# A change to a kernel

A Trainium2 kernel in raw Bass. Each change is traced through the code before it is run; then its result is given, and at the end why.

## The inputs

From the reference program:

~~~python
D_MODEL = 1024
BATCH = 1
SEQ = 256
DEPTH = 2
N_A_LAYERS = DEPTH // 2
N_B_LAYERS = DEPTH - N_A_LAYERS
POOL_WINDOWS = (2, 4, 8, 16)
N_POOL_GROUPS = len(POOL_WINDOWS)
POOL_GROUP = D_MODEL // N_POOL_GROUPS
HEAD_DIM = 128
N_HEADS = D_MODEL // HEAD_DIM
MOBA_BLOCK = 256
MOBA_TOPK = 3
Q_CHUNK = 64
D_FF = ((8 * D_MODEL // 3 + 255) // 256) * 256
ROPE_THETA = 10000.0
EPS = 1e-6
N_SUBLAYERS = 3
N_MOD = 3 * N_SUBLAYERS
MACARON_WEIGHT = 0.5
DEPTH_2 = 1
CHUNK = 64
Q_BLOCK = 128
SSM_WIDTH = 1024
SSM_GROUP = 16
SSM_GROUPS = SSM_WIDTH // SSM_GROUP
SSM_STATE = 64
DT_MIN = 1e-3
DT_MAX = 1e-1
MLA_HEADS = 16
QK_NOPE = 64
QK_ROPE = 32
V_HEAD = 64
Q_LORA = 256
KV_LORA = 256
MLA_WIDTH = MLA_HEADS * V_HEAD
ROPE_BASE = 10000.0
IN_SPLITS = (SSM_WIDTH, SSM_WIDTH, Q_LORA, KV_LORA, QK_ROPE, MLA_WIDTH, D_MODEL, D_MODEL)
IN_WIDTH = sum(IN_SPLITS)
_drawn_inputs = setup_inputs
def setup_inputs(seed=0):
    out = dict(first_inputs(seed))
    for name, value in second_inputs(seed + 1).items():
        if name != "x":
            out[name + "_2"] = value
    return out
def setup_inputs(seed=0):
    import zlib
    import numpy as np
    out = dict(_drawn_inputs(seed))
    spreads = {}
    factors = {'kv_norm': 5.585,
     'k_norm': 8.0,
     'q_norm': 8.0,
     'b_ada_2': 5.838,
     'g_pre_2': 8.0,
     'ssm_log_dt_2': 31.88,
     'ssm_a_re_2': 64.0,
     'ssm_a_im_2': 24.328,
     'ssm_b_re_2': 36.48,
     'ssm_b_im_2': 36.208,
     'ssm_c_re_2': 35.024,
     'ssm_c_im_2': 37.456,
     'b_glu_2': 64.0,
     'g_q_norm_2': 8.0,
     'g_kv_norm_2': 8.0,
     'g_post_2': 64.0}
    for name, (base, spread) in spreads.items():
        noise = np.random.default_rng([zlib.crc32(name.encode()), seed]).standard_normal(out[name].shape)
        drawn = base * np.exp(spread * noise) if base else spread * noise
        out[name] = __import__('jax').numpy.asarray(drawn.astype(out[name].dtype))
    for name, factor in factors.items():
        out[name] = (out[name] * factor).astype(out[name].dtype)
    return out
~~~

## The kernel

This version passes the check below. Parts that the changes do not touch are left out, as marked.

~~~python
from contextlib import ExitStack
import numpy as np
import concourse.bass as bass
from concourse import mybir
F32 = mybir.dt.float32
F32R = mybir.dt.float32r
I32 = mybir.dt.int32
ALU = mybir.AluOpType
ACT = mybir.ActivationFunctionType
AX = mybir.AxisListType.X
P = 128
D = 1024
KT = D // P
T = 256
FFN_TILES = 22
# ... lines 16 to 24 left out
UNIT, N_UNITS = {}, 0
for _name, _n in PHASES:
    UNIT[_name] = N_UNITS
# ... lines 28 to 36 left out
M_LAYER = [0, 88]
M_KV, M_2 = 72, 160
N_MOD = 184
# ... lines 40 to 46 stand in the diff
    OWNER += {"x": ["d", "a"], "y": ["a", "d"]}.get(_who, [_who] * 2) * (_n // 2) + [_who] * (_n % 2)
TILE_UNITS = {"pool": None, "qup": ("qup", 0, 2), "kvup": ("kvup", 0, 3)}
FINISHED, _parts = {}, 0
# ... lines 50 to 80 left out
NCH = T // STEP
CH = 8
LAGS = STEP + 1
OUT_AT = [1, 3, 6, 8, 11]
V_AT = {2: (0, 1, 2, 3), 5: (4, 5), 10: (6, 7)}
# ... lines 86 to 92 stand in the diff
    return TILE["att2+zm"] + 2 * g
LATE = (1, 2, 3)
LATE_STAGE = {1: 2, 2: 3, 3: 6}
def head_unit(f, n):
    return (UNIT["head2"] if f == 2 else FFN_BASE[f]) + n
def g_unit(f, j):
    return (head_unit(f, 0) if j < 2 else FFN_BASE[f]) + (2 * j if j < 2 else 3 * j - (2 if f in LATE else 1))
# ... lines 100 to 105 left out
def rows_before(stage):
    return KT * sum(n not in LATE_STAGE.values() for n in range(stage))
def build_program(nc, stream, gstream, c_rows_d, k_tab_d, vecs_d, cons_d, mask2_d, band_d, xin, pos_d, ssm_bw, ssm_bn, ssm_c, out):
    with ExitStack() as ctx:
        def sb(name, shape, dt=F32):
            return ctx.enter_context(nc.sbuf_tensor(name, shape, dt))
        def sem(name):
            return ctx.enter_context(nc.semaphore(name))
# ... lines 114 to 123 left out
        a_hi, a_lo = as_hi[:, :, 0:T], as_lo[:, :, 0:T]
# ... lines 125 to 133 left out
        coef = sb("coef", [P, 9, 32])
        mods = sb("mods", [P, N_MOD])
        eps_root = sb("eps_root", [P, 1])[:]
        att_s = sb("att_s", [P, 2, 16])
# ... lines 138 to 146 left out
        def region(kb, shape):
            return region_at(kb * 256, shape)
        rx = region(36, [T])
# ... lines 150 to 158 left out
        t_buf = region(56, [KT, T])
# ... lines 160 to 193 left out
            return gel_pairs[:, f // 2, 0, (f % 2) * T:(f % 2 + 1) * T]
        def gel_at(f):
            return gel_pairs[:, f // 2, 1, (f % 2) * T:(f % 2 + 1) * T]
# ... lines 197 to 209 stand in the diff
            return nc.dram_tensor(name, shape, F32, kind="Internal").ap()
        a_dram = scratch("a_dram", (32, 2 * P))
        w_dram = scratch("w_dram", (STEP - 1, KT, P, P))
# ... lines 213 to 218 stand in the diff
        used = sem("used")
        g_quarter = [[sem(f"g_quarter{i}{q}") for q in range(4)] for i in range(2)]
        g_done = sem("g_done")
# ... lines 222 to 226 left out
        c_in, mask_in, out_st = sem("c_in"), sem("mask_in"), sem("out_st")
        a_turned, a_copied, a_stored, a_in = sem("a_turned"), sem("a_copied"), sem("a_stored"), sem("a_in")
        bw_in, w_made, w_stored, ba_in = sem("bw_in"), sem("w_made"), sem("w_stored"), sem("ba_in")
        ca_done, bn_in, k_done, k_copied = sem("ca_done"), sem("bn_in"), sem("k_done"), sem("k_copied")
        k_made, k_stored, tt_clear, tt_in = sem("k_made"), sem("k_stored"), sem("tt_clear"), sem("tt_in")
        u_stored, u_in, gel_stored, gel_in = sem("u_stored"), sem("u_in"), sem("gel_stored"), sem("gel_in")
# ... lines 233 to 239 stand in the diff
        shift_cols, sq_pair, scaled_done, late_hh = sem("shift_cols"), sem("sq_pair"), sem("scaled_done"), sem("late_hh")
        shifts_out = sem("shifts_out")
# ... lines 242 to 254 left out
        af_done, ah_done, al_done = sem("af_done"), sem("ah_done"), sem("al_done")
# ... lines 256 to 259 left out
        bu_done, bu_free, zz_done = sem("bu_done"), sem("bu_free"), sem("zz_done")
        y_done, gel_done, gv_done = sem("y_done"), sem("gel_done"), sem("gv_done")
        zm_done, glm_done = sem("zm_done"), sem("glm_done")
        zero_cols = sem("zero_cols")
        fin_done = sem("fin_done")
        done_sem = {"used": used, "part": part_done}
        def wait_tile(eng, o):
            which, n = FINISHED[o]
            eng.wait_ge(done_sem[which], n)
        def wait_freed(eng, o):
            who, n = freed_count(o)
            eng.wait_ge(freed[who], n)
        def vec(name, a=0, n=1):
            return vecs[:, VEC[name] + a:VEC[name] + a + n]
        def con(name, n):
            return cons[:, CON[name]:CON[name] + n]
        ident, ones = con("ident", P), con("ones", P)
        cos1, sin1 = con("cos1", T), con("sin1", T)
        STAGE = [(M_LAYER[0], 8 + M_LAYER[0], ("norm_g", 0)), (24, 32, ("norm_g", 8)), (48, 56, ("norm_g", 16)),
                 (88, 96, ("norm_g", 24)), (M_KV, M_KV + 8, ("kv_norm", 0)), (112, 120, ("norm_g", 32)),
                 (136, 144, ("norm_g", 40)), (M_2, M_2 + 8, ("g_pre", 0))]
        N_STAGES = len(STAGE)
# ... lines 282 to 285 left out
        def load_unit(sp, u, slot, i=0):
# ... lines 287 to 289 left out
        def split_hi(act, u, i=0):
            act.wait_ge(landed[u % LAND], i * (16 * 12 // LAND) + 16 * (u // LAND + 1))
            if u >= RING:
                act.wait_ge(used, i * 12 + (u - RING + 1))
            nc.scalar.copy(w_hi[:, u % RING], land[:, u % LAND]).then_inc(hi_done, 1)
        def split_lo(dve, u, i=0):
            dve.wait_ge(hi_done, i * 12 + (u + 1))
            nc.vector.tensor_tensor(w_lo[:, u % RING], land[:, u % LAND], w_hi[:, u % RING].bitcast(F32),
                                    ALU.subtract).then_inc(lo_done, 1)
        def products(pe, outs, pairs, start=True, stop=True, **kw):
            last = None
            for n, (lh, ll, rh, rl) in enumerate(pairs):
                first, end = start and n == 0, stop and n == len(pairs) - 1
                nc.tensor.matmul(outs, lh, rh, start=first, stop=False, **kw)
                nc.tensor.matmul(outs, lh, rl, start=False, stop=False, **kw)
                last = nc.tensor.matmul(outs, ll, rh, start=False, stop=end, **kw)
            return last
        def w_tile(u, a, n):
            return w_hi[:, u % RING, a:a + n], w_lo[:, u % RING, a:a + n]
        block = ctx.enter_context(nc.Block())
        @block.sync
        def _(sp):
# ... lines 312 to 318 left out
            def units(name, n):
# ... lines 320 to 397 left out
            sp.dma_start(con("mask", 3 * P), mask2_d).then_inc(mask_in, 16)
            units("lat", 4)
            units("kr", 1)
# ... lines 401 to 404 left out
            units("u", 6)
            units("qup", 4)
# ... lines 407 to 412 stand in the diff
            sp.wait_ge(tt_clear, 1)
            k_rows = k_dram.rearrange("f (j g p) m -> g p (f j) m", j=4, g=2)
# ... lines 415 to 439 left out
            for k in range(4):
# ... lines 441 to 443 left out
                sp.wait_ge(gel_done, 2 * k + 2)
# ... lines 445 to 450 left out
                load_unit(sp, u, u % LAND)
                u += 1
# ... lines 453 to 464 stand in the diff
                if n:
                    pe.wait_ge(rt_done, n)
                for k in range(KT):
                    pe.wait_ge(sq_done, KT * n + k + 1)
                    m = nc.tensor.matmul(nrm[:, 0:T], ones, t_buf[:, k], start=(k == 0), stop=(k == KT - 1))
                m.then_inc(nrm_done, 1)
            def keep_busy(n, rows=cos1, n_out=7):
                for _ in range(n):
                    nc.tensor.matmul(yT[n_out], ones, rows, start=True, stop=True)
            def column_unit(u, o, hi, lo, split_sem=None, before=0, n_out=P):
                wait_bank(pe, o)
                pe.wait_ge(lo_done, u + 1)
                for k in range(KT):
                    if split_sem is not None:
                        pe.wait_ge(split_sem, before + k + 1)
                    pair = (*w_tile(u, k * n_out, n_out), hi[:, k], lo[:, k])
                    m = products(pe, tiles[0:n_out, o % 2, 0:T], [pair], start=(k == 0), stop=(k == KT - 1))
                m.then_inc(used, 1)
            def first_units(u, outs, hi, lo, before, fresh=(0, 1, 2), paired=True, between=None):
# ... lines 484 to 488 left out
                pe.wait_ge(lo_done, u + (2 if paired else 1))
# ... lines 490 to 493 left out
                for c in range(2 if paired else 1, 3):
                    pe.wait_ge(lo_done, u + c + 1)
# ... lines 496 to 510 left out
            def late_columns(u, o, hi, lo, sem_, before, late=1):
                early = KT - late
                for c in range(2):
                    wait_bank(pe, o + c)
                    pe.wait_ge(lo_done, u + c + 1)
                    for k in range(early):
                        if c == 0:
                            pe.wait_ge(sem_, before + k + 1)
                        products(pe, tiles[:, (o + c) % 2, 0:T], [(*w_tile(u + c, k * P, P), hi[:, k], lo[:, k])],
                                 start=(k == 0), stop=False)
                for c in range(2):
                    for k in range(early, KT):
                        if c == 0:
                            pe.wait_ge(sem_, before + k + 1)
                        m = products(pe, tiles[:, (o + c) % 2, 0:T],
                                     [(*w_tile(u + c, k * P, P), hi[:, k], lo[:, k])], start=False, stop=(k == KT - 1))
                    m.then_inc(used, 1)
# ... lines 528 to 692 left out
            for part, bank_done in enumerate((v_bank, k_bank)):
                for k in range(KT):
# ... lines 695 to 698 left out
                    for tt in range(2):
                        rows = (x_hi[:, k, tt * P:(tt + 1) * P], x_lo[:, k, tt * P:(tt + 1) * P])
# ... lines 701 to 757 left out
            def o_rows(h):
# ... lines 759 to 768 left out
                m.then_inc(used, 1)
# ... lines 770 to 794 left out
            for h in range(3, HEADS_1):
# ... lines 796 to 798 left out
                o_rows(h - 3)
                values1(h)
            for h in range(HEADS_1 - 3, HEADS_1):
                o_rows(h)
# ... lines 803 to 809 stand in the diff
                    pe.wait_ge(ca_done, STEP)
                for jj in range(4):
                    for r in range(2):
                        m = nc.tensor.matmul(acc4[32 * jj:32 * jj + 32, 3, 64 * f:64 * f + 64], bn[:, r, 4 * f + jj],
# ... lines 814 to 817 left out
            for f in range(KT):
                lag_step(f)
            first_columns(UNIT["lat"], TILE["lat"], KT * 7)
            column_unit(UNIT["lat"] + 3, TILE["lat"] + 3, x_hi, x_lo)
# ... lines 822 to 827 stand in the diff
                    m = nc.tensor.matmul(nrm[:, q * T:(q + 1) * T], ones, lat_sq[:, 2 * q + k], start=(k == 0),
                                         stop=(k == 1))
            m.then_inc(lsum_done, 1)
            for n in range(2, 6):
                column_unit(UNIT["u"] + n, TILE["u"] + n, x_hi, x_lo)
            for n in range(4):
                u = UNIT["qup"] + n
                pe.wait_ge(lo_done, u + 1)
                if n == 0:
                    pe.wait_ge(al_done, 2)
                for pair in range(2):
# ... lines 839 to 844 left out
                    m.then_inc(used if pair else part_done, 1)
            def kvup_unit(n):
                u = UNIT["kvup"] + n
                pe.wait_ge(lo_done, u + 1)
                if n == 0:
                    pe.wait_ge(al_done, 4)
# ... lines 851 to 865 left out
                m.then_inc(used, 1)
            for n in range(3):
                kvup_unit(n)
            def beside(g):
                if g < 0:
                    for n in range(2):
                        column_unit(UNIT["u2"] + n, TILE["u2"] + n, x_hi, x_lo)
# ... lines 873 to 878 stand in the diff
            def state_in(f):
                if f == 0:
# ... lines 881 to 884 left out
                for jj in range(4):
                    for r in range(2):
                        for g in range(2):
                            rows, c = slice(64 * g, 64 * g + 64), r * T + jj * NCH
# ... lines 889 to 891 left out
            def state_out(f):
                if f == 0:
                    pe.wait_ge(tt_in, 16 * 2 * STEP)
                if f % 2 == 0:
                    pe.wait_ge(zz_done, f // 2 + 1)
                if f >= 2:
                    pe.wait_ge(gel_done, f - 1)
                z = ssm_z[(f // 2) % 2]
                for jj in range(4):
                    j, jz = 4 * f + jj, 4 * (f % 2) + jj
                    for g in range(2):
                        rows = slice(64 * g, 64 * g + 64)
# ... lines 904 to 918 left out
            late_columns(UNIT["glu"], TILE["glu"], a_hi, a_lo, al_done, 12, 2)
            for n in range(2, 16):
                column_unit(UNIT["glu"] + n, TILE["glu"] + n, a_hi, a_lo)
# ... lines 922 to 935 stand in the diff
            def link(ins):
                chain[0] += 1
                ins.then_inc(act_s, 1)
                act.wait_ge(act_s, chain[0])
# ... lines 940 to 942 left out
            def squares(n, ready, last_unit=None, beside=None):
                nc.scalar.activation(eps_root, con("eps", 1), ACT.Sqrt)
                for k in range(KT):
                    ready(k)
                    nc.scalar.square(t_buf[:, k], x[:, k]).then_inc(sq_done, 1)
                    if beside is not None and k < KT - 1:
                        split_hi(act, beside + k)
                act.wait_ge(nrm_done, n + 1)
                nc.scalar.activation(rx, nrm[:, 0:T], ACT.Sqrt, bias=con("eps", 1), scale=1.0 / D).then_inc(rt_done, 1)
# ... lines 952 to 958 left out
            def norm_hi_tile(stage, k, t, hi):
                act.wait_ge(t_done, rows_before(stage) + k + 1)
                nc.scalar.activation(hi[:, k], t[:, k], ACT.Identity,
                                     bias=coef[:, stage, 8 + k:9 + k]).then_inc(xh_done, 1)
            def late_rows(f, stage, n, ready, before=None, after=None):
                nc.scalar.activation(eps_root, con("eps", 1), ACT.Sqrt)
                for k in range(KT):
                    ready(k)
                    nc.scalar.activation(late_in[f][0][:, k, 0:T], x[:, k], ACT.Identity,
                                         scale=coef[:, stage, k:k + 1]).then_inc(xh_done, 1)
# ... lines 969 to 979 stand in the diff
                    nc.scalar.activation(eps_root, con("eps", 1), ACT.Silu)
            def late_shifts(f, j, i, per, a=0, n=2):
                act.wait_ge(used, i * 3 * per + ((u_unit(f, j) if a + n > 1 else g_unit(f, j)) + 1))
                b = 2 * (j % 2) + a
                nc.scalar.copy(shift_s[:, j % 2, a:a + n], quad[:, b:b + n, T]).then_inc(shifts_out, 1)
            def late_silu(f, j, i, per):
                act.wait_ge(shifts_out, i * per + ((FFN_TILES + 1) * LATE.index(f) + j + 1))
                act.wait_ge(scaled_done, i * per + (FFN_TILES * LATE.index(f) + j + 1))
                nc.scalar.activation(gate_up[:, j % 2, 0], gate_up[:, j % 2, 0], ACT.Silu,
                                     bias=shift_s[:, j % 2, 0:1]).then_inc(silu_done, 1)
            def late_hi(f, j, i, per):
                nd = OWNER[:TILE[f"ffn{f}"]].count("d")
                act.wait_ge(freed["d"], i * per + (nd + j + 1))
                act.wait_ge(used, i * 3 * per + (FFN_BASE[f] + 3 * j) if j or per else head_unit(f, 0))
                nc.scalar.copy(h_hi[:, j % 2], gate_up[:, j % 2, 1]).then_inc(late_hh, 1)
# ... lines 995 to 1029 left out
            def key_steps(part, m):
# ... lines 1031 to 1036 left out
                elif (part, m) == (1, 0):
                    nc.scalar.activation(q_r[:, 0], q_r[:, 0], ACT.Sqrt, bias=con("eps", 1),
                                         scale=1.0 / HEAD_DIM).then_inc(k_rooted, 1)
                elif part == 1 and m >= 2 or part == 2 and m < 2:
                    act.wait_ge(k_factor, 1)
                    n = 4 * (part - 1) + m - 2
                    for c, tt, head in cols[4 * n:4 * n + 4]:
                        nc.scalar.activation(k_raw[:, tt, head], k_raw[:, tt, head], ACT.Identity,
                                             scale=q_r[:, 0, c:c + 1]).then_inc(k_scaled, 1)
# ... lines 1046 to 1067 left out
            def evacuate(o, src, dst, func=ACT.Copy, **kw):
                wait_tile(act, o)
                nc.scalar.activation(dst, src, func, **kw).then_inc(freed["a"], 1)
            def tile_of(name, n):
                return tiles[:, (TILE[name] + n) % 2, 0:T]
            def exps(n, g, ws, scale):
                sm, pt = ws[g % 2]
                act.wait_ge(mx_done, n + 1)
                for h in range(2):
                    for qt, cols in SEEN:
                        r = 2 * qt + h
                        nc.scalar.activation(sm[:, h, cols], sm[:, h, cols], ACT.Exp, bias=att_s[:, g % 2, 4 + r:5 + r],
                                             scale=scale, accum_out=att_s[:, g % 2, 8 + r:9 + r]).then_inc(ex_done, 1)
# ... lines 1081 to 1153 left out
            def q_root(half):
                act.wait_ge(q_sums, half + 1)
                c = 3 * P + 8 * half
                nc.scalar.activation(q_r[:, 0, 8 * half:8 * half + 8], nrm[:, c:c + 8], ACT.Sqrt, bias=con("eps", 1),
                                     scale=1.0 / HEAD_DIM).then_inc(q_roots, 1)
            def exp_head(h):
                act.wait_ge(shift1, h + 1)
                for qt, cols in ((0, slice(0, P)), (1, slice(P, 3 * P))):
                    nc.scalar.activation(sm1[:, h % 4, cols], sm1[:, h % 4, cols], ACT.Exp,
                                         bias=att1_s[:, 1, h % 2, qt:qt + 1], scale=q_r[:, 1, 2 * h + qt:2 * h + qt + 1],
                                         accum_out=att1_s[:, 2, h % 2, qt:qt + 1]).then_inc(exp1, 1)
# ... lines 1165 to 1204 left out
            squares(6, lambda k: act.wait_ge(x_upd, 4 * KT + k + 1), UNIT["lat"] + 3)
            norm_hi(7)
            act.wait_ge(k_done, 1)
            nc.scalar.copy(ksb.rearrange("p f m -> p (f m)"), acc4[:, 3]).then_inc(k_copied, 1)
            next_unit = [UNIT["lat"] + 4]
            def ahead(n=1):
                for _ in range(n):
                    if next_unit[0] < N_UNITS:
                        split_hi(act, next_unit[0])
                        next_unit[0] += 1
            for n in range(4):
                evacuate(TILE["lat"] + n, third if n == 2 else tile_of("lat", n), lat_raw[:, n])
                ahead()
                wait_freed(act, TILE["lat"] + n)
                nc.scalar.square(lat_sq[:, n], lat_raw[:, n]).then_inc(lsq_done, 1)
            wait_tile(act, TILE["kr"])
            nc.scalar.copy(kr_buf[64:96, 0], tile_of("kr", 0)[64:96])
            nc.scalar.copy(kr_buf[64:96, 1], tile_of("kr", 0)[96:P]).then_inc(freed["a"], 1)
            ahead()
            def u_evacuate(name, n, f):
# ... lines 1225 to 1236 stand in the diff
                        nc.scalar.copy(a_hi[:, k], lat_n[:, k]).then_inc(ah_done, 1)
            for n in range(4):
                ahead()
# ... lines 1240 to 1305 left out
            for n in range(KT):
                if n >= 2:
                    act.wait_ge(gv_done, n - 1)
                evacuate(TILE["glu"] + 2 * n, tile_of("glu", 2 * n), sig_t[:, n % 2], ACT.Sigmoid,
                         bias=vec("b_glu", 8 + n))
                if n < KT - 1:
                    ahead(2)
                if n >= 1:
                    act.wait_ge(gv_done, n)
                    nc.scalar.copy(x_hi[:, n - 1], gel_at(n - 1)).then_inc(xh_done, 1)
            act.wait_ge(gv_done, KT)
            nc.scalar.copy(x_hi[:, 7], gel_at(7)).then_inc(xh_done, 1)
            ahead(2)
            nc.scalar.activation(eps_root, con("eps", 1), ACT.Sqrt)
            for n in range(KT):
# ... lines 1321 to 1333 stand in the diff
            blocks = [G_PRE]
            V = nc.vector
            def link(ins):
                chain[0] += 1
                ins.then_inc(dve_s, 1)
                dve.wait_ge(dve_s, chain[0])
            def g_part(b, q, vector, i=0):
                rows = g_land[:, b % 2, q]
                dve.wait_ge(g_quarter[b % 2][q], i * 16 + 16 * (b // 2 + 1))
                V.scalar_tensor_tensor(out=rows, in0=rows, scalar=1.0, in1=c_rows[vector], op0=ALU.mult, op1=ALU.mult,
                                       accum_out=mods[:, bass.ds(i * 8 + (4 * b + q), 1)]).then_inc(g_done, 1)
# ... lines 1345 to 1347 left out
            def hidden(f, j, i, per):
# ... lines 1349 to 1354 left out
                if j >= 2 or per:
                    dve.wait_ge(used, i * 12 + (FFN_BASE[f] + 3 * (j - 2) + 4 + 1))
# ... lines 1357 to 1371 left out
            def late_hidden(f, j, i, per):
                nd = OWNER[:TILE[f"ffn{f}"]].count("d")
                dve.wait_ge(silu_done, i * per + (FFN_TILES * f + j + 1))
                V.scalar_tensor_tensor(out=gate_up[:, j % 2, 1], in0=gate_up[:, j % 2, 1],
                                       scalar=shift_s[:, j % 2, 1:2], in1=gate_up[:, j % 2, 0],
                                       op0=ALU.add, op1=ALU.mult).then_inc(freed["d"], 1)
# ... lines 1378 to 1388 left out
            def late_rows(f, stage, n):
                hi, lo = late_in[f]
                for k in range(KT):
                    dve.wait_ge(xh_done, KT * stage + k + 1)
                    V.scalar_tensor_tensor(out=lo[:, k, 0:T], in0=x[:, k], scalar=coef[:, stage, k:k + 1],
                                           in1=hi[:, k, 0:T].bitcast(F32), op0=ALU.mult,
                                           op1=ALU.subtract).then_inc(xl_done, 1)
                for k in range(0, KT, 2):
# ... lines 1397 to 1405 stand in the diff
                if isinstance(weight, float):
                    link(V.tensor_scalar(coef[:, stage, 16:24], coef[:, stage, 24:32], 1.0, weight, ALU.add, ALU.mult))
                else:
                    link(V.scalar_tensor_tensor(out=coef[:, stage, 16:24], in0=coef[:, stage, 24:32], scalar=1.0,
                                                in1=weight, op0=ALU.add, op1=ALU.mult))
            def norm_coef(stage):
                sh, sc, (gname, g0) = STAGE[stage]
                dve.wait_ge(g_done, 4 * blocks[0])
                link(V.tensor_tensor(coef[:, stage, 24:32], mods[:, sc:sc + 8], vec("bias", sc, 8), ALU.add))
                link(V.scalar_tensor_tensor(out=coef[:, stage, 0:8], in0=coef[:, stage, 24:32], scalar=1.0,
                                            in1=vec(gname, g0, 8), op0=ALU.add, op1=ALU.mult))
                V.tensor_tensor(coef[:, stage, 8:16], mods[:, sh:sh + 8], vec("bias", sh, 8),
                                ALU.add).then_inc(coef_done, 1)
                dve.wait_ge(coef_done, stage + 1)
            def root(n):
                dve.wait_ge(rt_done, n + 1)
                link(V.reciprocal(rx, rx))
# ... lines 1423 to 1427 left out
            def norm_tile(stage, k, t, factor=rx):
                V.scalar_tensor_tensor(out=t[:, k], in0=x[:, k], scalar=coef[:, stage, k:k + 1], in1=factor,
                                       op0=ALU.mult, op1=ALU.mult).then_inc(t_done, 1)
            def norm_lo(stage, k, t, hi, lo):
                n = stage
                dve.wait_ge(xh_done, KT * n + k + 1)
                dve.wait_ge(t_done, rows_before(stage) + k + 1)
                V.scalar_tensor_tensor(out=lo[:, k], in0=t[:, k], scalar=coef[:, stage, 8 + k:9 + k],
                                       in1=hi[:, k].bitcast(F32), op0=ALU.add, op1=ALU.subtract).then_inc(xl_done, 1)
# ... lines 1437 to 1454 left out
            def out_part(n):
# ... lines 1456 to 1741 left out
            for k in range(KT):
                if k < KT - 2:
                    dve.wait_ge(y_bank, 9 + k // 2 + 1)
                else:
                    dve.wait_ge(used, UNIT["o"] + HEADS_1)
# ... lines 1747 to 1751 left out
            def ahead(n=1):
                for _ in range(n):
                    if next_unit[0] < N_UNITS:
                        split_lo(dve, next_unit[0])
                        next_unit[0] += 1
            def a_part(k, src, ah, signal):
                dve.wait_ge(ah_done, ah)
                V.tensor_tensor(a_lo[:, k], src, a_hi[:, k].bitcast(F32), ALU.subtract).then_inc(signal, 1)
# ... lines 1760 to 1762 left out
            ahead(3)
            dve.wait_ge(k_copied, 1)
            for f in range(KT):
                m = V.scalar_tensor_tensor(out=ksb[:, f, 0:16], in0=con("eye16", 16), scalar=vec("ssm_d", f),
                                           in1=ksb[:, f, 0:16], op0=ALU.mult, op1=ALU.add)
            m.then_inc(k_made, 1)
# ... lines 1769 to 1775 stand in the diff
                    ahead()
                if n == 2:
                    dve.wait_ge(lrt_done, 1)
                    for q, (name, k0) in enumerate((("g_q", 0), ("g_kv", 2))):
                        half = rh[:, q * T:(q + 1) * T]
                        link(V.reciprocal(half, half))
                        for k in range(2):
                            V.scalar_tensor_tensor(out=lat_n[:, k0 + k], in0=lat_raw[:, k0 + k], scalar=vec(name, k),
                                                   in1=half, op0=ALU.mult, op1=ALU.mult).then_inc(af_done, 1)
# ... lines 1785 to 1788 left out
                if n == 4:
# ... lines 1790 to 1793 left out
                    V.tensor_tensor(kr_buf[96:P, 0], rope_t[R, 0, 0], rope_t[R, 0, 1], ALU.add).then_inc(kr_done, 1)
            def q2_turn(g):
                o = TILE["qup"] + g
                wait_tile(dve, o)
                V.tensor_tensor(q2[:, 2 * g:2 * g + 2], tiles[:, o % 2].rearrange("p (h t) -> p h t", h=2),
                                q_tab.unsqueeze(1).to_broadcast([P, 2, T]), ALU.mult).then_inc(freed["d"], 1)
# ... lines 1800 to 1830 left out
            def ssm_part(n):
                k, part = divmod(n, 4)
                (cs, sn), v, (m0, m1), z = rot_t[k % 2], ssm_v, (ssm_m[:, 0], ssm_m[:, 1]), ssm_z[k % 2]
                if part == 0:
# ... lines 1835 to 1840 left out
                    bank = acc4[:, 2 * (k % 2):2 * (k % 2) + 2]
# ... lines 1842 to 1854 left out
                else:
                    rows = lambda t: t.rearrange("p (j c) -> p j c", c=NCH)[:, :, 0:NCH - 1]
# ... lines 1857 to 1872 left out
            for i, (nm, n) in enumerate(GATES):
# ... lines 1874 to 1877 left out
                if nm == "glm":
                    wait_freed(dve, TILE["glm"] + n)
# ... lines 1880 to 1886 left out
            for n in range(KT):
                wait_tile(dve, TILE["glu"] + 2 * n + 1)
                wait_freed(dve, TILE["glu"] + 2 * n)
                V.scalar_tensor_tensor(out=gel_at(n), in0=tiles[:, (TILE["glu"] + 2 * n + 1) % 2, 0:T],
                                       scalar=vec("b_glu", n), in1=sig_t[:, n % 2], op0=ALU.add,
                                       op1=ALU.mult).then_inc(freed["d"], 1)
                wait_freed(dve, TILE["glu"] + 2 * n + 1)
# ... lines 1894 to 1896 left out
                for k in range(max(n - 1, 0), n if n < KT - 1 else KT):
                    dve.wait_ge(xh_done, KT * N_STAGES + k + 1)
                    V.tensor_tensor(x_lo[:, k], gel_at(k), x_hi[:, k].bitcast(F32), ALU.subtract).then_inc(xl_done, 1)
            ahead(2)
            for n in range(KT):
                wait_tile(dve, TILE["brs"] + n)
                V.tensor_tensor(gel_at(n), tiles[:, (TILE["brs"] + n) % 2, 0:T], gs_t[:, n],
                                ALU.mult).then_inc(freed["d"], 1)
                wait_freed(dve, TILE["brs"] + n)
                V.tensor_tensor(mrg[:, n], mrg[:, n], gel_at(n), ALU.add).then_inc(af_done, 1)
                if n < KT - 1:
                    ahead()
                if n:
# ... lines 1910 to 1926 stand in the diff
            G = nc.gpsimd
            def link(ins):
                chain[0] += 1
                ins.then_inc(pool_s, 1)
                pool.wait_ge(pool_s, chain[0])
            def cmul(out_, a, b, tmp, last=None):
# ... lines 1933 to 1941 left out
                else:
                    m.then_inc(last, 1)
# ... lines 1944 to 2041 left out
def columns(w):
    k, n = w.shape
    return w.reshape(k // P, P, n // P, P).transpose(2, 1, 0, 3).reshape(n // P, P, -1)
def turned(w):
    return np.concatenate([w, w[..., -16:], w[..., -32:-16]], axis=-1)
def ffn_units(f, w_in, w_out):
    gate_up, rows = columns(w_in), w_out.reshape(FFN_TILES, P, D)
# ... lines 2049 to 2057 left out
def constants():
# ... lines 2059 to 2078 left out
    rows, t = np.arange(P)[:, None], np.arange(T)[None, :]
# ... lines 2080 to 2091 left out
def kernel(**inp):
# ... lines 2093 to 2097 left out
    parts = [
# ... lines 2099 to 2108 left out
        a["w_kv_up_2"][0].reshape(2, P, 4, 512).transpose(2, 1, 0, 3).reshape(4, P, -1),
        columns(w_in2[:, 768:1024]),
        columns(w_in2[:, 2592:3616]),
        columns(w_in2[:, 1024:2048]),
        columns(a["w_br_mla_2"][0]),
        columns(w_in2[:, 4640:5664]),
# ... lines 2115 to 2121 stand in the diff
    gstream = np.concatenate([blocks(a["ada_w"][0]), blocks(a["kv_ada_w"]), blocks(a["ada_w"][1]),
                              blocks(a["w_ada_2"][0])])
    bias = np.concatenate([a["ada_b"][0], a["kv_ada_b"], a["ada_b"][1], a["b_ada_2"][0]])
    states = lambda v: v.reshape(32, P).T
# ... lines 2126 to 2148 left out
    arrays = {
        "stream": stream, "gstream": gstream, "c_rows": np.concatenate([a["c"], a["c_2"]]),
        "k_tab": k_tab, "vecs": vecs, "cons": cons, "mask2": mask2, "band": band,
        "x_t": a["x"][0].T.reshape(KT, P, T).transpose(1, 0, 2),
        "pos": np.tile(a["positions_2"], (64, 1)).astype(np.int32), "ssm_bw": ssm_bw,
        "ssm_bn": ssm_bn, "ssm_c": ssm_c,
    }
    arrays = {name: np.ascontiguousarray(v) for name, v in arrays.items()}
# ... lines 2157 to 2163 stand in the diff
~~~

## The check

Each version is built for the chip and then run in the instruction-level simulator with its race detector on. The run must end, and the outputs must be finite and agree with the reference within bounds. A version can fail by a data race, a semaphore race, a deadlock, NaN or inf, wrong values, a read of memory that it has not written, or a refusal by the build. The simulator fills memory that was never written with NaN and refuses most reads of bytes that still belong to an earlier tile.

## Change 1, to the kernel above

~~~diff
--- before.py
+++ after.py
@@ -40,7 +40,7 @@
 TILES = [("ffn0", 22, "d"), ("pool", 8, "d"), ("ffn1", 22, "d"), ("ffn2", 22, "d"),
          ("ffn3", 22, "d"), ("lat", 4, "a"), ("kr", 1, "a"),
          ("u", 6, "a"), ("qup", 8, "d"), ("kvup", 12, "a"), ("u2", 2, "a"), ("att2+zm", 16, "x"), ("zs", 8, "a"),
-         ("brm", 8, "a"), ("glm", 8, "a"), ("gls", 8, "a"), ("glu", 16, "y"), ("brs", 8, "d"), ("out", 8, "a")]
+         ("brm", 8, "a"), ("glm", 8, "a"), ("gls", 8, "a"), ("glu", 16, "y"), ("brs", 8, "d")]
 TILE, OWNER = {}, []
 for _name, _n, _who in TILES:
     TILE[_name] = len(OWNER)
@@ -86,7 +86,6 @@
 Y_AT = [8, 14, 20, 26]
 HI_AT = {19: (0, 1, 2, 3), 26: (4, 5)}
 GATES = [(_name, _n) for _name in ("zs", "brm", "glm", "gls") for _n in range(KT)]
-LAST = [(0, 4), (4, 6), (6, 8)]
 def zm_tile(n):
     return TILE["att2+zm"] + 2 * n + 1
 def att2_tile(g):
@@ -197,13 +196,16 @@
         zs_t = region(40, [KT, T])
         mrg = region(48, [KT, T])
         gs_t = region(16, [KT, T])
-        o_raw = region(8, [KT, T])
+        o_rows, post_row = region(8, [2, D]), region(56, [D])
+        out_sums, out_part, out_root = att_s[:, 0, 0:4], att_s[:, 1, 0:2], att_s[:, 1, 2:4]
         acc4 = ctx.enter_context(nc.psum_tensor("acc4", [P, 4, 512], F32))
         quad = ctx.enter_context(nc.psum_tensor("quad", [P, 4, 512], F32))
         tiles, nrm, av_bank = quad[:, 0:2], quad[:, 2], quad[:, 3]
         yT = [acc4[:, n // 2, (n % 2) * T:(n % 2 + 1) * T] for n in range(KT)]
         y_out = [nrm, av_bank]
         third = acc4[:, 0, 0:T]
+        x_turned = [(nrm[:, T:], slice(7, 8)), (acc4[:, 0, T:], slice(6, 7)), (av_bank, slice(0, 2)),
+                    (acc4[:, 1], slice(2, 4)), (acc4[:, 2], slice(4, 6))]
         late_sum = acc4[:, 3, 0:T]
         qacc = [acc4[:, h % 4, (h // 4) * T:(h // 4 + 1) * T] for h in range(HEADS_1)]
         def scratch(name, shape):
@@ -213,6 +215,7 @@
         u_dram = scratch("u_dram", (KT, P, T))
         k_dram = scratch("k_dram", (KT, P, STEP * 16))
         g_dram = scratch("g_dram", (KT, P, T))
+        post_dram = scratch("post_dram", (KT, P))
         landed = [sem(f"landed{i}") for i in range(LAND)]
         hi_done = sem("hi_done")
         lo_done = sem("lo_done")
@@ -233,7 +236,9 @@
         freed = {"d": sem("freed_d"), "a": sem("freed_a")}
         part_done = sem("part_done")
         x_upd = sem("x_upd")
-        sq_sum = sem("sq_sum")
+        x_turn, x_home = sem("x_turn"), sem("x_home")
+        post_made, post_stored, post_in = sem("post_made"), sem("post_stored"), sem("post_in")
+        out_bank, out_rooted, out_weighed = sem("out_bank"), sem("out_rooted"), sem("out_weighed")
         sq_done, nrm_done, rt_done = sem("sq_done"), sem("nrm_done"), sem("rt_done")
         t_done, xh_done, xl_done = sem("t_done"), sem("xh_done"), sem("xl_done")
         silu_done, hh_done, h_done = sem("silu_done"), sem("hh_done"), sem("h_done")
@@ -407,6 +412,8 @@
             sp.wait_ge(k_made, 1)
             sp.dma_start(k_dram.rearrange("f c m -> c f m"), ksb).then_inc(k_stored, 16)
             units("kvup", 4)
+            sp.wait_ge(post_made, 1)
+            sp.dma_start(post_dram.rearrange("k p -> p k"), coef[:, 8, 0:8]).then_inc(post_stored, 16)
             units("u2", 2)
             units("zm", 4)
             sp.wait_ge(k_stored, 16)
@@ -453,12 +460,16 @@
                 sp.wait_ge(gel_stored, 128 * (k + 1))
                 sp.dma_start(gel_pairs[:, k, 1].rearrange("p (f t) -> p f t", f=2),
                              g_dram[2 * k:2 * k + 2].rearrange("f c t -> c f t")).then_inc(gel_in, 16)
+            sp.wait_ge(zz_done, 4)
+            sp.wait_ge(post_stored, 16)
+            sp.dma_start(post_row, post_dram.rearrange("k p -> (k p)").unsqueeze(0).to_broadcast([P, D])).then_inc(post_in, 16)
             for u in range(u, N_UNITS):
                 load_unit(sp, u, u % LAND)
-            for n, (a, b) in enumerate(LAST):
-                sp.wait_ge(fin_done, n + 1)
-                sp.dma_start(out[:, a:b], x[:, a:b]).then_inc(out_st, 16)
-            sp.wait_ge(out_st, 16 * len(LAST))
+            for b in range(4):
+                half = slice((b % 2) * 512, (b % 2 + 1) * 512)
+                sp.wait_ge(fin_done, b + 1)
+                sp.dma_start(out[:, b // 2, half], o_rows[:, b // 2, half]).then_inc(out_st, 16)
+            sp.wait_ge(out_st, 16 * 4)
         @block.tensor
         def _(pe):
             def sum_squares(n):
@@ -803,7 +814,12 @@
             late_head(3, 6)
             ffn_late(3)
             sum_squares(6)
-            keep_busy(3)
+            for bank, tiles_x in x_turned:
+                for n, k in enumerate(range(tiles_x.start, tiles_x.stop)):
+                    for tt in range(2):
+                        m = nc.tensor.transpose(bank[:, (2 * n + tt) * P:(2 * n + tt + 1) * P],
+                                                x[:, k, tt * P:(tt + 1) * P], ident)
+            m.then_inc(x_turn, 1)
             def lag_step(f):
                 if f == 0:
                     pe.wait_ge(bn_in, 16)
@@ -822,6 +838,7 @@
             column_unit(UNIT["kr"], TILE["kr"], x_hi, x_lo)
             for n in range(2):
                 column_unit(UNIT["u"] + n, TILE["u"] + n, x_hi, x_lo)
+            pe.wait_ge(x_home, 1)
             for q in range(2):
                 for k in range(2):
                     pe.wait_ge(lsq_done, 2 * q + k + 1)
@@ -873,6 +890,7 @@
                 else:
                     column_unit(UNIT["zm"] + g, zm_tile(g), x_hi, x_lo)
             pe.wait_ge(k_copied, 1)
+            pe.wait_ge(x_home, 5)
             attention(0, 8, att2_tile, q2, k2, v2, P, V_2, ws2, lambda g: (
                 wait_freed(pe, TILE["qup"] + g), pe.wait_ge(kb_done, 1), wait_freed(pe, TILE["kvup"] + (11 if g > 1 else 2))), beside,
                       lambda: kvup_unit(3))
@@ -922,14 +940,24 @@
             late_columns(UNIT["brs"], TILE["brs"], x_hi, x_lo, xl_done, KT * N_STAGES)
             for n in range(2, KT):
                 column_unit(UNIT["brs"] + n, TILE["brs"] + n, x_hi, x_lo)
-            late_columns(UNIT["out"], TILE["out"], a_hi, a_lo, al_done, 20)
-            for n in range(2, KT):
-                column_unit(UNIT["out"] + n, TILE["out"] + n, a_hi, a_lo)
-            pe.wait_ge(rt_done, 7)
-            pe.wait_ge(sq_sum, KT - 2)
-            nc.tensor.matmul(nrm[:, 0:T], ones, t_buf[:, 0], start=True, stop=False)
-            pe.wait_ge(sq_done, KT * 8)
-            nc.tensor.matmul(nrm[:, 0:T], ones, t_buf[:, KT - 1], start=False, stop=True).then_inc(nrm_done, 1)
+            def out_rows(units, tt, c, last=False):
+                rows = []
+                for n in units:
+                    u, k = UNIT["out"] + n, slice(tt * P, (tt + 1) * P)
+                    rows.append((a_hi[:, n, k], a_lo[:, n, k], *w_tile(u, c * 512, 512)))
+                return products(pe, acc4[:, 2 * tt + c], rows, start=units[0] == 0, stop=last)
+            for n in range(KT - 2):
+                pe.wait_ge(lo_done, UNIT["out"] + n + 1)
+                pe.wait_ge(al_done, 20 + n + 1)
+                for tt in range(2):
+                    for c in range(2):
+                        m = out_rows([n], tt, c)
+                m.then_inc(used, 1)
+            pe.wait_ge(lo_done, UNIT["out"] + KT)
+            pe.wait_ge(al_done, 20 + KT)
+            for tt in range(2):
+                for c in range(2):
+                    out_rows([KT - 2, KT - 1], tt, c, last=True).then_inc(out_bank, 1)
         @block.scalar
         def _(act):
             chain = [0]
@@ -969,11 +997,11 @@
                 for k in range(KT):
                     nc.scalar.square(t_buf[:, k], x[:, k]).then_inc(sq_done, 1)
                 split_hi(act, head_unit(f, 3))
-                split_hi(act, head_unit(f, 4))
                 if before is not None:
                     before()
                 act.wait_ge(nrm_done, n + 1)
                 nc.scalar.activation(rx_late, late_sum, ACT.Sqrt, bias=con("eps", 1), scale=1.0 / D).then_inc(rt_done, 1)
+                split_hi(act, head_unit(f, 4))
                 if after is not None:
                     after()
                 else:
@@ -1225,12 +1253,19 @@
                 evacuate(TILE[name] + n, tile_of(name, n).rearrange("p (c t) -> p t c", t=STEP),
                          uT[:, f].rearrange("p (t c) -> p t c", t=STEP))
                 ahead()
+            def row_home(n):
+                bank, tiles_x = x_turned[n]
+                act.wait_ge(x_turn, 1)
+                nc.scalar.copy(x[:, tiles_x].rearrange("p k t -> p (k t)"), bank).then_inc(x_home, 1)
+            row_home(0)
             for n in range(6):
                 u_evacuate("u", n, n)
                 if n == 1:
                     act.wait_ge(lsum_done, 1)
                     nc.scalar.activation(rh[:], nrm[:], ACT.Sqrt, bias=con("eps", 1),
                                          scale=1.0 / 256).then_inc(lrt_done, 1)
+                if n < 4:
+                    row_home(n + 1)
                 if n in (2, 3):
                     for k in (2 * n - 4, 2 * n - 3):
                         act.wait_ge(af_done, k + 1)
@@ -1321,13 +1356,19 @@
                 ahead()
                 act.wait_ge(af_done, 12 + n + 1)
                 nc.scalar.copy(a_hi[:, n], mrg[:, n]).then_inc(ah_done, 1)
-            for n in range(KT):
-                wait_tile(act, TILE["out"] + n)
-                nc.scalar.square(t_buf[:, n], tile_of("out", n)).then_inc(sq_done, 1)
-                evacuate(TILE["out"] + n, tile_of("out", n), o_raw[:, n], ACT.Identity, scale=coef[:, 8, n:n + 1])
-                ahead()
-            act.wait_ge(nrm_done, 8)
-            nc.scalar.activation(rx, nrm[:, 0:T], ACT.Sqrt, bias=con("eps", 1), scale=1.0 / D).then_inc(rt_done, 1)
+            ahead(KT)
+            for tt in range(2):
+                for c in range(2):
+                    b = 2 * tt + c
+                    act.wait_ge(out_bank, b + 1)
+                    link(nc.scalar.activation(t_buf[:, 2 * b:2 * b + 2].rearrange("p k t -> p (k t)"), acc4[:, b], ACT.Square,
+                                              accum_out=out_sums[:, b:b + 1]))
+                    if c == 0:
+                        link(nc.scalar.activation(out_part[:, tt:tt + 1], out_sums[:, b:b + 1], ACT.Identity,
+                                                  bias=con("eps", 1), scale=1.0 / D))
+                    else:
+                        nc.scalar.activation(out_root[:, tt:tt + 1], out_sums[:, b:b + 1], ACT.Sqrt,
+                                             bias=out_part[:, tt:tt + 1], scale=1.0 / D).then_inc(out_rooted, 1)
         @block.vector
         def _(dve):
             chain = [0]
@@ -1397,9 +1438,9 @@
                     dve.wait_ge(sq_done, KT * n + k + 2)
                     V.tensor_tensor(t_buf[:, k], t_buf[:, k], t_buf[:, k + 1], ALU.add).then_inc(sq_pair, 1)
                 split_lo(dve, head_unit(f, 3))
-                split_lo(dve, head_unit(f, 4))
                 dve.wait_ge(rt_done, n + 1)
                 link(V.reciprocal(rx_late, rx_late))
+                split_lo(dve, head_unit(f, 4))
             def gate_coef(stage, col, weight):
                 dve.wait_ge(g_done, 4 * blocks[0])
                 link(V.tensor_tensor(coef[:, stage, 24:32], mods[:, col:col + 8], vec("bias", col, 8), ALU.add))
@@ -1769,7 +1810,7 @@
             ahead(2)
             dve.wait_ge(g_done, 4 * N_G)
             link(V.tensor_tensor(coef[:, 8, 24:32], mods[:, 176:184], vec("bias", 176, 8), ALU.add))
-            link(V.tensor_tensor(coef[:, 8, 0:8], coef[:, 8, 24:32], vec("g_post", 0, 8), ALU.mult))
+            V.tensor_tensor(coef[:, 8, 0:8], coef[:, 8, 24:32], vec("g_post", 0, 8), ALU.mult).then_inc(post_made, 1)
             R = slice(64, 96)
             for n in range(6):
                 if n != 2:
@@ -1910,17 +1951,34 @@
                     a_part(n - 1, mrg[:, n - 1], 28 + n, al_done)
             a_part(7, mrg[:, 7], 36, al_done)
             ahead(KT + 1)
-            dve.wait_ge(sq_done, KT * 7 + 1)
-            for n in range(1, KT - 1):
-                dve.wait_ge(sq_done, KT * 7 + n + 1)
-                V.tensor_tensor(t_buf[:, 0], t_buf[:, 0], t_buf[:, n], ALU.add).then_inc(sq_sum, 1)
-                dve.wait_ge(sq_sum, n)
-            root(7)
-            for n, (a, b) in enumerate(LAST):
-                V.tensor_tensor(o_raw[:, a:b], o_raw[:, a:b], rx.unsqueeze(1).to_broadcast([P, b - a, T]),
-                                ALU.mult).then_inc(t_done, 1)
-                dve.wait_ge(t_done, rows_before(N_STAGES) + n + 1)
-                V.tensor_tensor(x[:, a:b], x[:, a:b], o_raw[:, a:b], ALU.add).then_inc(fin_done, 1)
+            def bank_rows(b):
+                return o_rows[:, b // 2, (b % 2) * 512:(b % 2 + 1) * 512]
+            def out_weigh(b):
+                dve.wait_ge(out_bank, b + 1)
+                V.tensor_tensor(bank_rows(b), acc4[:, b], post_row[:, (b % 2) * 512:(b % 2 + 1) * 512],
+                                ALU.mult).then_inc(out_weighed, 1)
+            def out_factor(tt):
+                dve.wait_ge(out_rooted, tt + 1)
+                link(V.reciprocal(out_root[:, tt:tt + 1], out_root[:, tt:tt + 1]))
+            def out_finish(b):
+                tt, c = divmod(b, 2)
+                rows = bank_rows(b).rearrange("p (k t) -> p k t", k=4)
+                dve.wait_ge(out_weighed, b + 1)
+                V.scalar_tensor_tensor(out=rows, in0=rows, scalar=out_root[:, tt:tt + 1],
+                                       in1=x[:, 4 * c:4 * c + 4, tt * P:(tt + 1) * P],
+                                       op0=ALU.mult, op1=ALU.add).then_inc(fin_done, 1)
+            dve.wait_ge(x_home, 5)
+            dve.wait_ge(post_in, 16)
+            out_weigh(0)
+            out_weigh(1)
+            out_factor(0)
+            out_finish(0)
+            out_weigh(2)
+            out_finish(1)
+            out_weigh(3)
+            out_factor(1)
+            out_finish(2)
+            out_finish(3)
         @block.gpsimd
         def _(pool):
             chain = [0]
@@ -2115,7 +2173,7 @@
         columns(w_in2[:, 3616:4640]),
         columns(a["w_glu_2"][0]).reshape(2, KT, P, WIDTH)[::-1].transpose(1, 0, 2, 3).reshape(16, P, WIDTH),
         columns(a["w_br_ssm_2"][0]),
-        columns(a["w_out_2"][0]),
+        a["w_out_2"][0].reshape(KT, P, D),
     ]
     stream = np.concatenate(parts)
     blocks = lambda w: w.reshape(D, -1, 4, P).transpose(1, 3, 2, 0)
@@ -2157,7 +2215,7 @@
     nc = bacc.Bacc("TRN2", target_bir_lowering=False, num_devices=1)
     args = [nc.dram_tensor(f"in_{name}", v.shape, mybir.dt.from_np(v.dtype), kind="ExternalInput").ap()
             for name, v in arrays.items()]
-    out = nc.dram_tensor("out_t", (P, KT, T), F32, kind="ExternalOutput").ap()
+    out = nc.dram_tensor("out_t", (P, 2, D), F32, kind="ExternalOutput").ap()
     build_program(nc, *args, out)
     r = run_bass_kernel_spmd(nc, [{f"in_{name}": v for name, v in arrays.items()}], core_ids=[0])
-    return r.results[0]["out_t"].transpose(1, 0, 2).reshape(D, T).T.reshape(1, T, D)
+    return r.results[0]["out_t"].transpose(1, 0, 2).reshape(1, T, D)
~~~

### Trace

1. Hunks in order.
- `TILES` loses `("out", 8, "a")`, and `LAST` goes.
- `o_raw` becomes `o_rows = region(8, [2, D])`. New are `post_row = region(56, [D])`, the `out_*` views of `att_s`, and `x_turned` over quad banks 2 and 3 and acc4 banks 0, 1, 2.
- New DRAM `post_dram` and new semaphores x_turn, x_home, post_made, post_stored, post_in, out_bank, out_rooted, out_weighed. `sq_sum` goes.
- sync: stores `coef[:, 8, 0:8]`, broadcasts it into `post_row`, and makes four output stores.
- tensor: transposes of `x` replace `keep_busy(3)`; x_home waits at 1 and 5; `out_rows` into acc4 banks 0..3.
- scalar: `split_hi(head_unit(f, 4))` moved later; `row_home(0..4)`; Square of each output bank with `accum_out`, then roots.
- vector: `split_lo(..., 4)` moved later; `post_made`; weigh, factor and finish steps.
- host: `w_out_2` packed by rows, output shape `(P, 2, D)`.

2. Layout of the product. Unit n is `w_out[n*128:(n+1)*128, :]`, and `w_tile(u, c*512, 512)` takes 512 of its columns. The stationary operand is `a_hi[:, n, tt*P:...]`, K=128 by M=128 tokens. The output is acc4 bank 2*tt+c, 512 fp32 = 2 KiB, exactly one bank. start is true only for n=0 and stop only in the last call with units 6 and 7. Each bank has a single open group. This is legal, and the result is tokens by features.

3. Layout of x. For `(av_bank, slice(0, 2))`, k=0 fills columns 0:256 and k=1 fills 256:512, each as tt=0 then tt=1. `row_home` copies this flat to x[:, 0:2]. Then x[p, k, tt*128+f] is token tt*128+p, feature k*128+f. `out_finish` reads x[:, 4c:4c+4, tt*P:...], which matches rows of bank 2tt+c viewed as (4, 128). The five entries cover k = 7, 6, 0-1, 2-3, 4-5, all eight. The host transpose `(P, 2, D)` to `(2, P, D)` to `(T, D)` is right.

4. Are the transposes of x early? sum_squares(6) waits `sq_done, KT*n + k + 1` for each k, and ACT squares x only after `x_upd, 4*KT + k + 1`. The finished x thus reaches PE through ACT. The overwrite in row_home waits `x_turn, 1`. The visible DVE reads in `norm_tile` for stage 7 precede t_done, which norm_hi(7) awaits on ACT. Closed.

5. Does the first transpose share a bank with a reader? sum_squares(6) ends with a matmul on `nrm[:, 0:T]` that posts nrm_done. ACT then waits `nrm_done, n + 1` and reads `nrm[:, 0:T]` with Sqrt. PE next issues, with no wait between, transposes into `nrm[:, T:]`, the same 2 KiB bank and all quadrants. The Trainium skill's PSUM page says two engines on the same bank and quadrant collide even at disjoint columns. The removed `keep_busy(3)` wrote yT[7], which is acc4 bank 3. This is a real bank conflict on the printed lines, with timing deciding the overlap.

6. Later life of the parked banks. `lag_step` writes acc4 bank 3, not parked. The lsum matmuls write all of nrm after `pe.wait_ge(x_home, 1)`, and row_home(0) reads nrm[:, T:]. `third` is bank 0, columns 0:T: a start there clears bits, not data, so the parked upper half survives. attention waits `x_home, 5`. ACT reaches row_home(4) at n=3, before which it needs u tile 3, and PE issues u units 2..5 before attention. No cycle shows. Row_home(0) needs only x_turn, so PE's wait at 1 is also met.

7. Post row. `post_made` rises once after the coef write, and the store waits for it. The read-back waits `post_stored, 16`. p k in DRAM order (k p) gives feature k*128+p, which is correct. DVE waits `post_in, 16`. Who else uses those bytes afterwards? `region(kb, shape)` is `region_at(kb * 256, shape)`. One unit of kb is 256 fp32, 1 KiB per partition.

8. Addresses. `t_buf = region(56, [KT, T])` spans 56 to 64 KiB. `post_row = region(56, [D])` spans 56 to 60 KiB. So post_row[:, 0:512] is t_buf[:, 0:2], and post_row[:, 512:1024] is t_buf[:, 2:4]. The neighbours agree: mrg is 48 to 56 and zs_t 40 to 48.

9. The tail by hand, b=0. PE posts out_bank=1. ACT waits `out_bank, 1` and writes Square results to `t_buf[:, 0:2]`, 56 to 58 KiB. DVE waits `out_bank, 1` and reads `post_row[:, 0:512]`, the same 56 to 58 KiB, in out_weigh(0). No semaphore links ACT's write to DVE's read: out_weighed is never awaited by ACT, and out_rooted is awaited only in out_factor, later. An unordered write and read of the same SBUF bytes follows.

10. b=1: ACT writes `t_buf[:, 2:4]`, and out_weigh(1) reads post_row[:, 512:1024]. Again both only wait for out_bank 2. b=2: ACT writes t_buf[:, 4:6], beyond post_row. But out_weigh(2) comes after out_factor(0), which waits out_rooted 1, after ACT's squares of banks 0 and 1. There the read is ordered and certainly finds squares in place of the gate row. Tokens 128..255 get wrong values on every schedule.

11. Both engines also read the same PSUM bank at once: ACT's Square reads acc4[:, b], DVE's multiply reads acc4[:, b], each released by the same out_bank count. The PSUM page counts read against read as a collision as well.

12. Remaining places. The variance: out_part = s0/D + eps, then Sqrt(s1/D + out_part), both links awaited; sound. DVE's local `def out_part` and PE's local `def o_rows` shadow the outer names only within their own blocks; ACT uses the view, and sync and DVE use the outer o_rows as far as printed. The acc4 reuse by out_rows follows al_done 21, which stands after DVE's earlier bank reads. The last `used` increments drop, but the ring splits shown need only u-RING+1. The moved head_unit 4 splits keep hi before lo; the PE side of late lines is left out. The output stores wait fin_done b+1 and read only their own half.

13. Ranking. The transpose beside the Sqrt in nrm comes earliest but depends on overlap. The unordered ACT write and DVE read of 56 to 60 KiB has no ordering edge at all, so the race detector should report it. Wrong values for the second token tile would also follow but are seen only after the run. The forecast is a data race.

Verdict before the run: it fails with a data race (chance of passing: 4 in 100).

### Result

The version was refused by the build.

~~~text
ValueError: Your last dimension for post_dram ap.ap=[[1, 128], [128, 8]] isn't contiguous! This results in O(n) DMAs for 1 element each. Fix or silence with `dma_start(..., allow_slow_non_contiguous=True)` or `with nc.allow_non_contiguous_dma(reason=...)`, which add [1, 1] padding
  line 2219, in kernel: build_program(nc, *args, out)
  line 315, in build_program: @block.sync
  line 416, in _: sp.dma_start(post_dram.rearrange("k p -> p k"), coef[:, 8, 0:8]).then_inc(post_stored, 16)
~~~

## Trying a fix

The build refuses line 416, the store into `post_dram.rearrange("k p -> p k")`. `post_dram` was added with shape (KT, P) = (8, 128), so the turned view has pairs [1, 128] and [128, 8]. Its last dimension steps 128 elements, and the store would move 128 * 8 = 1024 runs of one element. Step 7 checked only the order of features. Storing (P, KT) straight makes each run 8 contiguous elements. Turning the read-back instead would repeat the slip, so that read must also stay flat: `post_row` then holds feature k*128+p at p*8+k, and `out_weigh` can step by 8 along SBUF. Silencing the message would keep the tiny runs. Steps 8 to 10 found a separate overlap, which the Square outputs cause; they belong in the upper half of `t_buf`.

~~~diff
--- before.py
+++ after.py
@@ -216,5 +216,5 @@
         k_dram = scratch("k_dram", (KT, P, STEP * 16))
         g_dram = scratch("g_dram", (KT, P, T))
-        post_dram = scratch("post_dram", (KT, P))
+        post_dram = scratch("post_dram", (P, KT))
         landed = [sem(f"landed{i}") for i in range(LAND)]
         hi_done = sem("hi_done")
@@ -414,5 +414,5 @@
             units("kvup", 4)
             sp.wait_ge(post_made, 1)
-            sp.dma_start(post_dram.rearrange("k p -> p k"), coef[:, 8, 0:8]).then_inc(post_stored, 16)
+            sp.dma_start(post_dram, coef[:, 8, 0:8]).then_inc(post_stored, 16)
             units("u2", 2)
             units("zm", 4)
@@ -463,5 +463,5 @@
             sp.wait_ge(zz_done, 4)
             sp.wait_ge(post_stored, 16)
-            sp.dma_start(post_row, post_dram.rearrange("k p -> (k p)").unsqueeze(0).to_broadcast([P, D])).then_inc(post_in, 16)
+            sp.dma_start(post_row, post_dram.rearrange("p k -> (p k)").unsqueeze(0).to_broadcast([P, D])).then_inc(post_in, 16)
             for u in range(u, N_UNITS):
                 load_unit(sp, u, u % LAND)
@@ -1362,5 +1362,5 @@
                     b = 2 * tt + c
                     act.wait_ge(out_bank, b + 1)
-                    link(nc.scalar.activation(t_buf[:, 2 * b:2 * b + 2].rearrange("p k t -> p (k t)"), acc4[:, b], ACT.Square,
+                    link(nc.scalar.activation(t_buf[:, 4 + 2 * c:6 + 2 * c].rearrange("p k t -> p (k t)"), acc4[:, b], ACT.Square,
                                               accum_out=out_sums[:, b:b + 1]))
                     if c == 0:
@@ -1956,5 +1956,7 @@
             def out_weigh(b):
                 dve.wait_ge(out_bank, b + 1)
-                V.tensor_tensor(bank_rows(b), acc4[:, b], post_row[:, (b % 2) * 512:(b % 2 + 1) * 512],
+                gains = post_row.rearrange("p (f k) -> p k f", k=KT)[:, 4 * (b % 2):4 * (b % 2) + 4]
+                V.tensor_tensor(bank_rows(b).rearrange("p (k f) -> p k f", k=4),
+                                acc4[:, b].rearrange("p (k f) -> p k f", k=4), gains,
                                 ALU.mult).then_inc(out_weighed, 1)
             def out_factor(tt):
~~~

Both DRAM views now end in a contiguous dimension, and `gains` restores feature order k*128+f. Square outputs fall in 60 to 64 KiB, clear of `post_row`, and `link` orders their reuse. No count changes. The risks left are earlier users of 56 to 60 KiB in left-out lines, and the shared PSUM banks of steps 5 and 11, which the patch does not order. Those could surface after the build, but a pass is the likelier outcome. Chance of passing: 68 in 100.

The patched version failed with a data race.

~~~text
PsumBankConflict: PSUM bank conflict (core 0): Activation READ(quad) and the earlier PE WRITE(quad) both use PSUM bank 6, partitions 0-31, and nothing orders them: the earlier instruction is PE instruction #7134 and engine Activation is only synchronized with PE instructions through #7132. Two engines may not access one 2048-byte PSUM bank within the same 32-partition quadrant at the same time, reads included and whether or not their bytes overlap (here partitions 0-127 on PE and 0-127 on Activation): the bank is one single-ported RAM per partition and the hardware does not arbitrate. On trn2 the NEFF runs to completion and NRT reports TRAINIUM_NC_ERROR_TYPE_PSUM_COLLISION (NRT_EXEC_COMPLETED_WITH_ERR, code 1004), a colliding read can return corrupted data and a colliding Activation or DVE write is mostly dropped; measured for every pairing of a PE write, an Activation read or write and a DVE read or write in one block, clean across quadrants and across banks. Order the two with a semaphore wait, or put them on different banks. (neuron-cc's scheduler fences such pairs, in a pass conc
~~~

### A second try, on top of the first

The first try's cause was right: the build now passes, and a fault that the refusal hid shows. It is step 5's. With acc4 in banks 0 to 3, quad starts at bank 4, so bank 6 is `nrm`. `sum_squares(6)` posts nrm_done; Activation then runs its Sqrt on `nrm[:, 0:T]`, while PE, without a wait, transposes into `nrm[:, T:]`. Activation is synchronized through PE #7132, the write is #7134. The transpose loop that replaced `keep_busy(3)` brought it. The Sqrt raises rt_done to 7, so PE must wait for that before it reuses the bank. The message counts reads too, so step 11 is the same slip: Square and `out_weigh` both read `acc4[:, b]` on out_bank alone. `out_rooted` follows both Squares of a tile. The message is cut after "conc".

~~~diff
--- before.py
+++ after.py
@@ -815,4 +815,5 @@
             ffn_late(3)
             sum_squares(6)
+            pe.wait_ge(rt_done, 7)
             for bank, tiles_x in x_turned:
                 for n, k in enumerate(range(tiles_x.start, tiles_x.stop)):
@@ -1956,4 +1957,5 @@
             def out_weigh(b):
                 dve.wait_ge(out_bank, b + 1)
+                dve.wait_ge(out_rooted, b // 2 + 1)
                 gains = post_row.rearrange("p (f k) -> p k f", k=KT)[:, 4 * (b % 2):4 * (b % 2) + 4]
                 V.tensor_tensor(bank_rows(b).rearrange("p (k f) -> p k f", k=4),
~~~

`squares(6)` raises rt_done to 7 without needing x_turn, so the PE wait is met and the Sqrt has left bank 6. In the tail both Squares of a tile are awaited before its root, so Vector reads each acc4 bank only afterwards; Activation needs nothing from Vector there, hence no cycle. Left are left-out users of the parked banks or of 56 to 60 KiB, and the bounds on values. These weigh less than the closed faults. Chance of passing: 77 in 100.

The patched version passed the check.

The run confirms the patches together; the patched version was not run on a chip. They cure the faults but order more than needed. On the printed lines only the `nrm` transposes need rt_done 7, yet all wait. `out_rooted` holds each `out_weigh` for both Squares and the root of its tile, so `out_weigh(0)` and `out_weigh(2)` can no longer run beside the Squares of banks 1 and 3, which lie in other banks. It also makes the out_bank wait redundant. The tail wait and the moved Square outputs were never tested alone.

## Why change 1 failed

The rule that decides the build is in its message: in raw Bass, as here, `dma_start` refuses a DRAM pattern whose last dimension is not contiguous, unless told to allow it. The Trainium skill's DMA page gives the cost of a strided last dimension, one descriptor per element. Before the change the output gate stayed in `coef` as a per-partition `scale`, so it crossed no DRAM view.

The second fault falls under the skill's PSUM rule: order engines by bank and quadrant, not by bytes. `keep_busy(3)` had kept to acc4 bank 3, away from the Sqrt in `nrm`.

On a chip. The build refuses this version, so no program exists and nothing reaches a chip.

The trace in hindsight. Step 7 left out what decides the build. It checked the order of elements, "feature k*128+p, which is correct", and also the semaphores, which the first try overlooks when it says "only the order of features", but never the step of the last dimension. The neighbouring `k_dram.rearrange("f c m -> c f m")` keeps m last and contiguous, which shows the contrast.

Step 5 was right, and the run of the first patch reported it. Step 13 let it depend on timing, but the checker asks only whether something orders the two accesses. Its forecast of a data race was false for this version, which the build refused first. The overlap of `post_row` with `t_buf` in steps 8 to 10 is in the printed addresses, and the shared read of `acc4[:, b]` in step 11 falls under the message's rule on reads. No run reported either: both patched versions send the squares to the upper half of `t_buf`, the message of the first shows only the `nrm` conflict, and the last makes `out_weigh` wait for `out_rooted`.

To carry over. When a change adds a DMA through a rearranged DRAM view, write out its [step, count] pairs and check that the last step is 1 or that the call allows the slow pattern, besides checking that the elements come in the right order. A transposed view of a row-major scratch tensor, like the one here, has a larger last step even when the values would be right.
